# A change to a kernel

A Trainium2 kernel in Tile. Each change is traced through the code before it is run; then its result is given, and at the end why.

## The inputs

From the reference program:

~~~python
D_MODEL = 1024
BATCH = 1
SEQ = 2048
DEPTH = 1
CHUNK = 64
BAND_PREV = 8
BAND = (BAND_PREV + 1) * CHUNK
REL_CLIP = 256
N_REL = REL_CLIP + CHUNK
W_A = D_MODEL // 2
HEAD_A = 64
H_A = W_A // HEAD_A
W_B = D_MODEL // 2
HEAD_B = 64
H_B = W_B // HEAD_B
DECAY_LORA = 64
A_LORA = 64
GATE_LORA = 128
D_FF = 4 * D_MODEL
ATT_COLS = 3 * W_A
RWKV_COLS = 3 * W_B + DECAY_LORA + A_LORA + GATE_LORA
GATE_COLS = 2 * D_MODEL
IN_COLS = ATT_COLS + RWKV_COLS + GATE_COLS
RMS_EPS = 1e-6
GN_EPS = HEAD_B * 1e-5
NEG_INF = -1e30
kernel_name = "chunked_attn_rwkv7_gated_hybrid"
_drawn_inputs = setup_inputs
def setup_inputs(seed: int = 0) -> dict:
    key = jax.random.key(seed)
    ks = jax.random.split(key, 24)
    L = DEPTH
    def nrm(k, shape, scale):
        return jax.random.normal(k, shape, jnp.float32) * scale
    return {
        "x": nrm(ks[0], (BATCH, SEQ, D_MODEL), 1.0),
        "pre_mix_g": 1.0 + nrm(ks[1], (L, D_MODEL), 0.05),
        "w_in": nrm(ks[2], (L, D_MODEL, IN_COLS), D_MODEL ** -0.5),
        "gate_bias": nrm(ks[3], (L, GATE_COLS), 0.1),
        "rel_bias": nrm(ks[4], (L, H_A, N_REL), 0.5),
        "shift_mu": jax.random.uniform(ks[5], (L, RWKV_COLS), jnp.float32),
        "w0": jax.random.uniform(ks[6], (L, W_B), jnp.float32, -5.0, 0.5),
        "w2": nrm(ks[7], (L, DECAY_LORA, W_B), 0.1),
        "a0": nrm(ks[8], (L, W_B), 0.1),
        "a2": nrm(ks[9], (L, A_LORA, W_B), A_LORA ** -0.5),
        "g2": nrm(ks[10], (L, GATE_LORA, W_B), GATE_LORA ** -0.5),
        "k_k": 0.85 + nrm(ks[11], (L, W_B), 0.05),
        "k_a": 1.0 + nrm(ks[12], (L, W_B), 0.05),
        "r_k": nrm(ks[13], (L, H_B, HEAD_B), 0.1),
        "ln_x_w": 1.0 + nrm(ks[14], (L, W_B), 0.05),
        "ln_x_b": nrm(ks[15], (L, W_B), 0.05),
        "proj_a": nrm(ks[16], (L, W_A, D_MODEL), W_A ** -0.5),
        "proj_b": nrm(ks[17], (L, W_B, D_MODEL), W_B ** -0.5),
        "w_out": nrm(ks[18], (L, D_MODEL, D_MODEL), D_MODEL ** -0.5),
        "post_mix_g": 1.0 + nrm(ks[19], (L, D_MODEL), 0.05),
        "pre_ffn_g": 1.0 + nrm(ks[20], (L, D_MODEL), 0.05),
        "w_up": nrm(ks[21], (L, D_MODEL, D_FF), D_MODEL ** -0.5),
        "w_down": nrm(ks[22], (L, D_FF, D_MODEL), D_FF ** -0.5),
        "post_ffn_g": 1.0 + nrm(ks[23], (L, D_MODEL), 0.05),
    }
def setup_inputs(seed=0):
    import zlib
    import numpy as np
    out = dict(_drawn_inputs(seed))
    spreads = {}
    factors = {}
    for name, (base, spread) in spreads.items():
        noise = np.random.default_rng([zlib.crc32(name.encode()), seed]).standard_normal(out[name].shape)
        drawn = base * np.exp(spread * noise) if base else spread * noise
        out[name] = __import__('jax').numpy.asarray(drawn.astype(out[name].dtype))
    for name, factor in factors.items():
        out[name] = (out[name] * factor).astype(out[name].dtype)
    return out
~~~

## The kernel

This version passes the check below. Parts that the changes do not touch are left out, as marked.

~~~python
import math
from contextlib import ExitStack
from itertools import chain
import concourse.bass as bass
import concourse.tile as tile
from concourse import mybir
from concourse.masks import make_identity
F32 = mybir.dt.float32
BF16 = mybir.dt.bfloat16
F32R = mybir.dt.float32r
AF = mybir.ActivationFunctionType
ALU = mybir.AluOpType
AX = mybir.AxisListType
PSUM = bass.MemoryType.PSUM
DRAM = bass.MemoryType.DRAM
P = 128
D = 1024
KB = D // P
FF = 4096
HW = 512
NP = 4
G = 512
GT = G // P
C = 64
# ... lines 25 to 51 left out
    "bk30": 474,
    "bo3": 474,
    "x0": 440,
    "z0": 48, "a0": 48, "ss0": 110, "v0": 110, "bk00": 131, "bk01": 131, "bo0": 131, "at0": 131, "A00": 146, "A01": 146,
    "z1": 146, "a1": 146, "ss1": 227, "v1": 227, "w0": 227, "bk10": 240, "bk11": 240, "bo1": 246, "at1": 240,
    "A10": 258, "A11": 258, "z2": 290, "a2": 290, "w1": 290,
    "ss2": 350, "v2": 350, "bk20": 384, "bk21": 384, "bo2": 390, "at2": 545, "A20": 396, "A21": 396,
    "z3": 404, "a3": 404, "w2": 545, "t10": 440, "ss3": 456, "v3": 474, "t20": 456, "ug0": 470, "ug1": 470,
    "at3": 600, "w3": 600,
    "yt10": 600, "yt11": 600, "t11": 626, "t21": 639, "ug2": 652, "ug3": 652,
}
BANKS = {
    **{f"bk{p}{h}": "r" for p in range(2) for h in range(2)}, "A01": "r", "A11": "r",
# ... lines 65 to 70 stand in the diff
GATE0 = 1536 + 1792
def advance(steps, n=None):
    while n is None or n > 0:
        if next(steps, steps) is steps:
            return
        n = n and n - 1
class Block:
    def __init__(self, tc, a, out):
        self.tc, self.nc, self.a, self.out = tc, tc.nc, a, out
        self.S = a["x"].shape[0]
        self.NG = self.S // G
    def load_raw(self, src, k, n):
        raw = self.wp.tile([P, k, n], F32, tag="raw", name="wraw")
        self.nc.sync.dma_start(raw, src)
        return raw
    def wsplit(self, src, tag, k, n, bufs=2, lower=None):
# ... lines 87 to 89 left out
        hi = w.tile([P, k, n], F32R, tag=tag + "h", bufs=bufs, name="whi")
        lo = w.tile([P, k, n], F32R, tag=tag + "l", bufs=bufs, name="wlo")
        self.split(hi, lo, raw, lower)
        return hi, lo
    def split(self, hi, lo, src, lower=None):
        high = self.high = self.nc.scalar.copy(hi, src)
        lower = lower or self.nc.vector
        self.low = lower.tensor_tensor(lo, src, hi.bitcast(F32), ALU.subtract).ins
        return high.ins
    def mm3(self, ps, terms, by_part=False):
        nc = self.nc
        n, last, mm = 0, 3 * len(terms) - 1, []
        pairs = [((lh, rh), (lh, rl), (ll, rh)) for lh, ll, rh, rl in terms]
        for l, r in chain(*(zip(*pairs) if by_part else pairs)):
            mm.append(nc.tensor.matmul(ps, l, r, start=n == 0, stop=n == last).ins)
            n += 1
        return mm
    def queue_behind(self, ins, first):
        info = mybir.DependencyInfo(mybir.DependencyClass.NoSync, mybir.DependencyReason.DATA)
        self.tc.add_manual_dep(ins, first.name, info, reason="order of TensorE's queue")
    def place(self, mm, n):
        self.places.append((mm.ins, n))
# ... lines 112 to 114 left out
    def bank_of(self, name):
        pool, tag = {"a": (self.pa, "a"), "r": (self.pr, "wus"), "y": (self.py, "y")}[BANKS.get(name, "a")]
        return lambda shape, label: pool.tile(shape, F32, tag=tag, name=label)
    def placed(self):
        for ins, n in self.places:
            self.queue_behind(ins, self.dl[n])
    def w_in(self, col):
        return self.a["w_in"][col // P].rearrange("p (k n) -> p k n", k=KB)
    def follow(self):
        for ins, done in zip((self.high.ins, self.low), self.emptied[-3] if len(self.emptied) > 2 else ()):
            if done is not None:
                self.queue_behind(ins, done.ins)
    def dense(self, col):
        first = bool(self.raws)
        wh, wl = self.wsplit(self.w_in(col), "w", KB, P, lower=self.nc.gpsimd if first else None)
        if first:
            n = 1 - len(self.raws)
            self.queue_behind(self.high.ins, self.highs[n])
        self.follow()
        ps = self.pd.tile([P, G], F32, tag="d", name="psd")
        terms = [(wh[:, k], wl[:, k], self.h[0][:, k], self.h[1][:, k]) for k in range(KB)]
        if first:
            pairs = [(u, h) for u, _, h, _ in terms] + [(v, h) for _, v, h, _ in terms] + [(u, l) for u, _, _, l in terms]
            self.mm = [
                self.nc.tensor.matmul(ps, l, r, start=n == 0, stop=n == len(pairs) - 1).ins
                for n, (l, r) in enumerate(pairs)
            ]
            self.queue_behind(self.mm[0], self.last_idle)
            if self.idle is not None:
                for i in range(BETWEEN):
                    self.queue_behind(self.mm[i + 1], self.idle(1, self.mm[i]))
                self.idle = None
        else:
            self.mm = self.mm3(ps, terms, True)
        self.dl += self.mm
        return ps
    def rstd(self, pool, ssq, scale, eps, post=None):
        nc = self.nc
        v = pool.tile([P, 1], F32, tag="rs_v", bufs=4, name="rs_v")
        v_ins = nc.gpsimd.tensor_scalar(v, ssq, scale, eps, ALU.mult, ALU.add)
        r = pool.tile([P, 1], F32, tag="rs_r", bufs=4, name="rs_r")
        r_ins = nc.gpsimd.tensor_tensor(r, v, self.nhalf[:, 0:1], ALU.pow)
        self.roots = v_ins.ins, r_ins.ins
        if post is not None:
            r2 = pool.tile([P, 1], F32, tag="rs_p", bufs=4, name="rs_p")
            nc.gpsimd.tensor_scalar(r2, r, post, None, ALU.mult)
            r = r2
        return r
    def gain(self, pool, src, name, bufs=1):
        t = pool.tile([P, D], F32, tag="gain", bufs=bufs, name=name)
        self.gained = self.nc.sync.dma_start(t, src[None, :].to_broadcast((P, D))).ins
        return t
    def constants(self, ctx, mixing):
        tc, nc, a = self.tc, self.nc, self.a
        keep = ctx.enter_context(tc.tile_pool(name="const", bufs=1))
        cp = mixing.enter_context(tc.tile_pool(name="mconst", bufs=1, side="right"))
        dp = ctx.enter_context(tc.tile_pool(name="scratch", bufs=1, space=DRAM))
        nrow = sum(n for _, n in ROWS)
        self.cst = cp.tile([P, nrow], F32, name="cst")
        nc.sync.dma_start(self.cst, a["cst"])
        off, at = {}, 0
# ... lines 176 to 179 left out
        self.ident = keep.tile([P, P], F32, name="ident")
        make_identity(nc, self.ident)
# ... lines 182 to 195 left out
        for h in range(2):
            nc.vector.tensor_copy(self.id64[h * C : h * C + C], self.ident[h * C : h * C + C, h * C : h * C + C])
        self.cmat = cp.tile([P, P], F32, name="cmat")
        nc.vector.scalar_tensor_tensor(
            self.cmat, self.bones.bitcast(F32), -1.0 / C, self.ident, op0=ALU.mult, op1=ALU.add
        )
        self.masks = cp.tile([P, 2, C], F32, name="masks")
        for t, op in ((self.masks[:, 1], ALU.is_gt), (self.masks[:, 0], ALU.is_ge)):
            nc.vector.memset(t, 1.0)
            for h in range(2):
                sl = t[h * C : h * C + C]
                nc.gpsimd.affine_select(
                    sl, sl, [[1, C]], op, 0.0, base=0, channel_multiplier=-1
# ... lines 209 to 214 left out
        self.st = [cp.tile([P, C], F32, name=f"st{p}") for p in range(NP)]
        for t in self.st:
# ... lines 217 to 220 left out
        with tc.tile_pool(name="setup", bufs=1, side="right") as sp:
            eye = sp.tile([2, 32, 16], F32, name="eye")
            nc.vector.memset(eye, 1.0)
            nc.gpsimd.affine_select(
                eye, eye, [[1, 32], [-2, 16]], ALU.is_equal, 0.0, base=0, channel_multiplier=-1
# ... lines 226 to 228 left out
            for x in ("w2", "a2"):
                raw2.append(sp.tile([P, HW], F32, name="raw2"+x))
                for h in range(2):
                    nc.sync.dma_start(raw2[-1][h * C : h * C + C], a[x])
            behind = lambda x: self.queue_behind(x.ins, self.last_low)
            for par in range(2):
                r = slice(par * C, par * C + C)
                nc.scalar.copy(self.wh[par], raw2[par])
                o = slice(C - par * C, P - par * C)
                nc.vector.memset(self.wl[par][o].bitcast(F32), 0.0)
                behind(nc.vector.tensor_tensor(
                    self.wl[par][r], raw2[par][r], self.wh[par][r].bitcast(F32), ALU.subtract
# ... lines 241 to 249 left out
        def derived(name, src, n, s1, s2=None):
            t = cp.tile([P, n], F32, name=name)
            if s2 is None:
                nc.vector.tensor_scalar(t, src, s1, None, ALU.mult)
            else:
                nc.vector.tensor_scalar(t, src, s1, s2, ALU.mult, ALU.add)
# ... lines 256 to 286 left out
    def alloc_h(self):
        hi = self.hp.tile([P, KB, G], F32R, tag="hh", name="hh")
        lo = self.hp.tile([P, KB, G], F32R, tag="hl", name="hl")
        return hi, lo
    def first_norm(self, sp, pt):
# ... lines 292 to 294 left out
        for t in range(GT):
            xs.append(sp.tile([P, D], F32, tag="x", bufs=GT, name="x"))
# ... lines 297 to 303 left out
        last = None
        def turn(n, behind=None):
            nonlocal last
            for i in range(n):
# ... lines 308 to 314 left out
                last = mm
# ... lines 316 to 324 left out
        first = self.scaled
# ... lines 326 to 332 left out
    def next_norm(self, g, sp, pt):
        pin, dma = self.tc.keep_in_program_order, self.nc.sync.dma_start
        xs = []
        def load(t):
            xs.append(sp.tile([P, D], F32, tag="x", bufs=2, name="x"))
# ... lines 338 to 381 left out
    def lower(self, ks, behind=None):
        hi, lo = self.h
# ... lines 384 to 391 left out
        ps = self.dense(RW0 + blk * P)
# ... lines 393 to 396 left out
        self.emptied.append((nc.scalar.activation(out, ps, AF.Copy, scale=self.omu[:, blk : blk + 1]), None))
# ... lines 398 to 402 left out
    def lora_wa(self, g):
        nc, lp = self.nc, self.lp
        rows = [slice(0, C), slice(C, P)]
# ... lines 406 to 408 left out
        self.lo = []
        for par in range(2):
# ... lines 411 to 416 left out
        ps = self.bank_of("za"[par] + str(p))([P, G], ("ps_z", "ps_a")[par])
# ... lines 418 to 430 left out
        nc.scalar.activation(lg, lg, AF.Tanh, scale=0.5)
# ... lines 432 to 434 left out
    def rwkv_pre(self, g, p, rp, NA, out, between):
        nc = self.nc
        pc = slice(p * P, (p + 1) * P)
        col = slice(p, p + 1)
# ... lines 439 to 466 left out
        nc.scalar.activation(Ei, cum, AF.Exp, scale=-1.0)
# ... lines 468 to 473 left out
        nc.scalar.activation(sq, k, AF.Square, scale=self.kk[:, col])
        pss = self.bank_of(f"ss{p}")([P, GT, 2], "ps_ss")
# ... lines 476 to 485 left out
        for par in range(2):
# ... lines 487 to 496 left out
        nc.scalar.activation(tk, ta, AF.Identity, scale=self.hka[:, col], bias=self.c1[:, col])
# ... lines 498 to 502 left out
        for par in range(2):
            rw = slice(par * C, par * C + C)
# ... lines 505 to 541 left out
        for h in range(2):
            cs = slice(h * 4, h * 4 + 4)
            pst = self.bank_of(f"bk{p}{h}")([P, 4, 2, C], "ps_bk")
# ... lines 545 to 559 left out
        for h in range(2):
            bank = self.bank_of(f"A{p}{h}")
            both = [bank([P, 4, P], "ps_A") for _ in range(2)]
            for j in range(4):
                c = h * 4 + j
                for par, psA in enumerate(both):
                    rw = slice(par * C, par * C + C)
# ... lines 567 to 579 left out
        for par in range(2):
# ... lines 581 to 614 left out
        for par in range(2):
# ... lines 616 to 618 left out
        for par in range(2):
            nc.gpsimd.tensor_copy(XT[par * C : par * C + 32, :, :, 0:32], XD[par * C : par * C + 32])
        self.X1, self.XT, self.Z = X1, XT, XZ[:, 1]
    def rwkv_blocks(self, Rs, b):
        nc, X1, XT = self.nc, self.X1, self.XT
        first, second = [], []
        Z = self.Z
        parts = [(slice(r, r + 32), slice(r + 32, r + C)) for r in (0, C)]
        ps = self.pa.tile([P, 2, NC, 32], F32, tag="a", name="ps_t1")
# ... lines 628 to 633 left out
        for lo, hi in parts:
            nc.scalar.copy(Z[hi], ps[hi])
        ps = self.pa.tile([P, 2, NC, 32], F32, tag="a", name="ps_t2")
# ... lines 637 to 643 left out
        for lo, hi in parts:
# ... lines 645 to 647 left out
    def rwkv_turn(self, p, AR):
        nc = self.nc
        rows = [slice(0, C), slice(C, P)]
        WA = self.xp.tile([P, NC, 2, C], F32, tag="WA", name="WA")
        ps = self.bank_of(f"at{p}")([P, 4, P], "ps_at")
# ... lines 653 to 656 left out
        for par in range(2):
# ... lines 658 to 660 left out
    def rwkv_values(self, p, R):
        nc = self.nc
        SV, BR, WA = (R[x] for x in ("SV", "BR", "WA"))
        rows = [slice(0, C), slice(C, P)]
        ps = self.bank_of(f"w{p}")([P, NC, C], "ps_w")
        for c in range(NC):
            for par in range(2):
                ow = rows[1 - par]
# ... lines 669 to 672 left out
    def rwkv_trans(self, b, Rs):
        nc, xp = self.nc, self.xp
        rows = [slice(0, C), slice(C, P)]
        halves = [slice(0, 4), slice(4, 8)]
        banks = ((self.pa, "a"), (self.pr, "wus"))
        for q, R in enumerate(Rs):
            XT, WA, SV = (R[x] for x in ("XT", "WA", "SV"))
            GT = R["GT"] = xp.tile([P, NC, C], F32, tag="GT", name="GT")
# ... lines 681 to 693 left out
        for q, R in enumerate(Rs):
            AR, SV, GT, BR = (R[x] for x in ("AR", "SV", "GT", "BR"))
            pool, tag = banks[q]
            TQ = R["TQ"] = xp.tile([P, NC, 2, C], F32, tag="TQ", name="TQ")
            for h, cs in enumerate(halves):
                ps = pool.tile([P, 4, 2, C], F32, tag=tag, name="ps_tq")
                for j in range(4):
                    c = h * 4 + j
                    for par in range(2):
                        nc.tensor.matmul(
                            ps[rows[par], j], GT[rows[par], c], BR[rows[par], c, par, 0:2], start=True, stop=True
                        )
                nc.vector.tensor_tensor(
                    TQ[:, cs, 0], ps[:, :, 0], self.id64[:, None, :].to_broadcast((P, 4, C)), ALU.add
                )
                nc.vector.tensor_tensor(TQ[:, cs, 1], ps[:, :, 1], AR[:, 0, cs], ALU.add)
            Y = R["Y"] = self.py.tile([P, NC, C], F32, tag="y", name="ps_y")
            for c in range(NC):
                for par in range(2):
                    nc.tensor.matmul(Y[rows[par], c], BR[:, c, par, 1], SV[:, c, par], start=c == 0, stop=False)
            S0 = R["S0"] = xp.tile([P, NC, C], F32, tag="GT", name="S0")
            ps = self.pa.tile([P, NC, C], F32, tag="a", name="ps_s0")
            for c in range(NC):
                for par in range(2):
                    nc.tensor.matmul(ps[rows[par], c], BR[:, c, par, 0], SV[:, c, par], start=True, stop=True)
            nc.vector.tensor_tensor(S0, ps, R["gC"][:, :, None].to_broadcast((P, NC, C)), ALU.mult)
            R["ST"] = xp.tile([P, NC - 1, C], F32, tag="ST", name="ST")
            yield
    def rwkv_chunk(self, p, c, R):
        nc = self.nc
        TQ, ST, Y = (R[x] for x in ("TQ", "ST", "Y"))
        S = self.st[p] if c == 0 else ST[:, c - 1]
        ps = self.pr.tile([P, C], F32, tag="wus", name="ps_st")
        rows = [slice(0, C), slice(C, P)]
        for r in rows:
            mm = nc.tensor.matmul(ps[r], TQ[r, c, 0], S[r], start=True, stop=True)
            if r.start == 0:
                self.pin(mm, f"st{p}{c}")
        for r in rows:
            nc.tensor.matmul(Y[r, c], TQ[r, c, 1], S[r], start=False, stop=c == NC - 1)
        nc.vector.scalar_tensor_tensor(
            ST[:, c] if c < NC - 1 else self.st[p], ps, R["gC"][:, c : c + 1], R["S0"][:, c],
            op0=ALU.mult, op1=ALU.add,
        )
    def rwkv_post(self, p, R):
        nc = self.nc
        pc = slice(p * P, (p + 1) * P)
        col = slice(p, p + 1)
# ... lines 742 to 745 left out
        nc.vector.tensor_reduce(var, yq, AX.X, ALU.add)
        nc.gpsimd.tensor_scalar(var, var, 1.0 / C, GN_EPS, ALU.mult, ALU.add)
# ... lines 748 to 750 left out
        nc.vector.tensor_tensor(yn, Y, rs[:, :, None].to_broadcast((P, NC, C)), ALU.mult)
# ... lines 752 to 756 left out
        for h in range(2):
            ps = self.pr.tile([C, 4, P], F32, tag="wus", name="ps_yt")
            for j in range(4):
                mm = nc.tensor.transpose(ps[:, j], yn[:, h * 4 + j], self.ident)
                if j == 0:
                    self.pin(mm, f"yt{p}{h}")
            cs = slice(h * 4, h * 4 + 4)
            nc.scalar.activation(
                yf3[0:C, cs], ps[:, :, 0:C], AF.Identity, scale=self.gw[0:C, col], bias=self.gb[0:C, col]
            )
            nc.scalar.activation(
                yf3[C:P, cs], ps[:, :, C:P], AF.Identity, scale=self.gwo[:, col], bias=self.gbo[:, col]
            )
        self.tc.keep_in_program_order(nc.vector.tensor_tensor(yf, yf, bv, ALU.add))
        ps = self.py.tile([P, G], F32, tag="y", name="ps_g")
        mm = self.mm3(ps, [(*(x[:, pc] for x in self.g2), *self.lg)])
        if f"g{p}" in PINS:
            self.places.append((mm[0], PINS[f"g{p}"]))
        nc.vector.tensor_tensor(yf, yf, ps, ALU.mult)
        nc.gpsimd.dma_start(self.yd[p], yf)
    def gate(self, i):
        nc = self.nc
        ps = self.dense(GATE0 + i * P)
        t = self.sp.tile([P, G], F32, tag="gate", bufs=2, name="gate")
        self.emptied.append((nc.scalar.activation(t, ps, AF.Tanh, scale=0.5, bias=self.hgb[:, i : i + 1]), None))
        nc.scalar.dma_start(self.gd[i], t)
    def phase_rwkv(self, g, quads):
        tc = self.tc
        with ExitStack() as ctx:
            def pool(name, bufs, **kw):
                return ctx.enter_context(tc.tile_pool(name=name, bufs=bufs, reuse_waits="tile", **kw))
            rp = pool("rw", 3)
# ... lines 789 to 793 left out
            self.pa = pool("rwpa", 2, space=PSUM)
            self.pr = pool("rwpr", 2, space=PSUM)
            self.py = pool("rwpy", 2, space=PSUM)
# ... lines 797 to 855 left out
            def load(b):
                sums.append(next(quads)(b))
# ... lines 858 to 872 left out
            load([self.tmp("cmb") for _ in range(4)])
            ops = chain(*sums)
            for i in range(19):
                advance(rec, 1)
                if i == 1:
                    load([self.tmp("cmb") for _ in range(4)])
# ... lines 879 to 886 left out
            advance(sums[-1], 2)
            gate()
            advance(sums[-1], 2)
            post = [self.rwkv_post(2 + q, nxt[q]) for q in range(2)]
            for p in post:
                advance(p, 1)
            gate(LAST)
            for p in post:
                advance(p)
            gate(2 * KB)
            self.placed()
    def recurrence(self, b, Rs):
        for c in range(NC):
# ... lines 900 to 905 stand in the diff
        first, lastg = g == 0, g == self.NG - 1
        KK = ap.tile([P, 2, 2, G], F32R, tag="KK", name="KK")
        VV = ap.tile([P, 2, GT, 2, 2, C], F32R, tag="VV", name="VV")
        if not first:
# ... lines 910 to 938 stand in the diff
        for t in range(GT):
            nc.scalar.copy(VV[:, 1, t, :, 0], pv4[:, t])
            nc.vector.tensor_tensor(VV[:, 1, t, :, 1], pv4[:, t], VV[:, 1, t, :, 0].bitcast(F32), ALU.subtract)
        if not lastg:
            nc.gpsimd.dma_start(self.kc[p], KK[:, :, 1].bitcast(F32))
            nc.gpsimd.dma_start(self.vc[p], VV[:, 1].bitcast(F32))
        self.finish(p - 1)
        advance(beside, 1)
# ... lines 947 to 1008 stand in the diff
            return
        nc, ap = self.nc, self.ap
        ya, sm = self.unscaled.pop(p)
# ... lines 1012 to 1018 stand in the diff
        nc.vector.tensor_tensor(ya, ya, ps, ALU.mult)
        self.split(self.ya[0][:, p], self.ya[1][:, p], ya)
        self.low_of_last = self.low
    def build_bias(self, sp, dp, behind):
        nc = self.nc
        self.skew = dp.tile([8, P * 769], F32, name="skew")
        band = self.band = dp.tile([8, 768], F32, name="band")
        ext = sp.tile([8, 768], F32, name="ext")
        nc.sync.dma_start(ext[:, 383:703], self.a["rel_rev"])
        nc.gpsimd.memset(ext[:, 703:768], 0.0)
        behind(nc.vector.tensor_scalar(ext[:, 383:703], ext[:, 383:703], -1.0, None, ALU.mult))
        nc.vector.tensor_copy(ext[:, 0:383], ext[:, 383:384].to_broadcast((8, 383)))
# ... lines 1031 to 1045 left out
    def load_bias(self, h):
        nc = self.nc
        t = self.ap.tile([P, 640], F32, tag="bias", name="bias")
        rows = self.skew[h][0 : P * 768].rearrange("(q m) -> q m", m=768)
        nc.sync.dma_start(t, rows[:, 127 : 127 + 640])
        return t
    def bias_corners(self):
        far = self.tmp("far", (P, C))
        self.nc.gpsimd.memset(far, -NEG)
        rows = self.skew[:, 0 : P * 768].rearrange("h (q m) -> q h m", m=768)
        for q, c in ((slice(0, C), 127 + 576), (slice(C, P), 127)):
            self.nc.sync.dma_start(rows[q, :, c : c + C], far[q, None, :].to_broadcast((C, 8, C)))
    def phase_attention(self, g):
        tc, nc = self.tc, self.nc
        self.yctx = ExitStack()
        yp = self.yctx.enter_context(tc.tile_pool(name="ya", bufs=1, side="right", reuse_waits="tile"))
        self.ya = self.alloc_y(yp)
        yp.tile([P, 120], F32, tag="pad", bufs=1, name="pad")
        self.bp = self.yctx.enter_context(tc.tile_pool(name="br", bufs=2, side="right", reuse_waits="tile"))
        with ExitStack() as ctx:
# ... lines 1066 to 1086 stand in the diff
            self.ap.tile([P, 80], F32, tag="pad", bufs=1, name="pad")
            y = self.load_y()
            self.finish(NP - 1)
            for i in range(KB):
                nc.gpsimd.dma_start(self.md[i], self.branch(y, 1, i))
    def alloc_y(self, yp):
        return [yp.tile([P, NP, G], F32R, tag="y" + x, bufs=1, name="y" + x) for x in "hl"]
    def load_y(self):
        nc, ap = self.nc, self.ap
        hi, lo = [ap.tile([P, NP, G], F32R, tag=t, name="y" + x) for t, x in (("KK", "h"), ("VV", "l"))]
        for p in range(NP):
            y = ap.tile([P, G], F32, tag=("y", "vf")[p % 2], bufs=1, name="yraw")
            nc.sync.dma_start(y, self.yd[p])
            self.split(hi[:, p], lo[:, p], y)
        return hi, lo
    def branch(self, y, br, i):
# ... lines 1103 to 1110 left out
        ps = self.pd.tile([P, G], F32, tag="d", name="ps_p")
        self.mm3(ps, [(wh[:, k], wl[:, k], y[0][:, k], y[1][:, k]) for k in range(NP)])
        self.emptied.append((None, nc.vector.scalar_tensor_tensor(t, t, 1.0, ps, op0=ALU.add, op1=ALU.mult)))
        return t
    def phase_merge(self, g, o, op, between, beside):
        tc, nc, a = self.tc, self.nc, self.a
        with ExitStack() as ctx:
            e = ctx.enter_context
            cp = e(tc.tile_pool(name="mgc", bufs=1, reuse_waits="tile"))
            po = e(tc.tile_pool(name="mgpo", bufs=4, space=PSUM, reuse_waits="tile"))
# ... lines 1121 to 1123 left out
            for i in range(KB):
                mb = self.bp.tile([P, G], F32, tag="mb", bufs=3, name="mb")
                nc.sync.dma_start(mb, self.md[i])
                t = self.branch(self.ya, 0, i)
                nc.vector.tensor_tensor(t, t, mb, ALU.add)
                self.merged = self.split(mh[:, i], ml[:, i], t)
            self.yctx.close()
            for n in range(2):
                ps = [po.tile([P, 512], F32, tag="o", name="ps_o") for _ in range(GT)]
                for k in range(KB):
# ... lines 1134 to 1136 left out
                    for t in range(GT):
                        ts = slice(t * P, (t + 1) * P)
                        for j, (l, r) in enumerate(((mh, wh), (mh, wl), (ml, wh))):
# ... lines 1140 to 1146 left out
                ns = slice(n * 512, (n + 1) * 512)
                for t in range(GT):
                    sq = op.tile([P, 512], F32, tag="sqo", bufs=2, name="sqo")
                    squares = nc.scalar.activation(sq, ps[t], AF.Square, accum_out=self.ssq[:, g, t, n : n + 1])
                    scaled = nc.vector.tensor_tensor(o[t][:, ns], ps[t], gp[:, ns], ALU.mult)
                if n == 0:
                    self.banks = squares.ins, scaled.ins
            advance(between)
    def residual(self, g, mp, bank):
        nc = self.nc
        for t in range(GT):
            ts = slice(t * P, (t + 1) * P)
# ... lines 1159 to 1163 left out
            nc.gpsimd.tensor_tensor(s[:, 0:1], s[:, 0:1], s[:, 1:2], ALU.add)
            r = self.rstd(mp, s[:, 0:1], 0.25 / D, RMS_EPS, post=0.5)
            nc.vector.scalar_tensor_tensor(x, o, r, x, op0=ALU.mult, op1=ALU.add)
            nc.gpsimd.dma_start(self.x1[g][ts], x)
            ssq = mp.tile([P, 1], F32, tag="ssqo", bufs=4, name="ssq2")
            nc.scalar.activation(o, x, AF.Square, accum_out=ssq)
            r = self.rstd(mp, ssq, 1.0 / D, RMS_EPS)
            self.queue_behind(nc.scalar.activation(o, x, AF.Copy, scale=r).ins, self.copied)
            yield
            for h in range(2):
                ps = bank()
                for j in range(4):
                    k = h * 4 + j
                    nc.tensor.transpose(ps[:, j], o[:, k * P : (k + 1) * P], self.ident)
                f = mp.tile([P, 4, P], F32, tag="hf", bufs=2, name="hf")
                g2 = self.g2c[:, h * 4 : h * 4 + 4, None].to_broadcast((P, 4, P))
                nc.vector.tensor_tensor(f, ps, g2, ALU.mult)
                nc.gpsimd.dma_start(self.ht[g][:, h * 4 : h * 4 + 4, ts], f)
            yield
    def combine(self, b, load, store):
# ... lines 1184 to 1187 left out
        for n, (o, x, y) in enumerate(((0, 1, 0), (1, 3, 1), (3, 3, 0), (2, 2, 3))):
            self.tc.keep_in_program_order(nc.vector.tensor_tensor(b[o], b[x], b[y], ALU.subtract))
# ... lines 1190 to 1194 left out
    def combinations(self, half):
        dma = self.nc.gpsimd.dma_start
        KH = KB // 2
        g0, g1 = (self.ht[2 * half + i] for i in range(2))
        for k in range(KH):
            src = (g0[:, k], g1[:, k], g0[:, KH + k], g1[:, KH + k])
            yield lambda b, get=dma, src=src, k=k: self.combine(
                b, lambda i, t: get(t, src[i]), lambda i, t: dma(self.td[half][:, i, k], t)
            )
    def down_combinations(self):
        dma = self.nc.gpsimd.dma_start
        rows = self.a["w_down"].rearrange("(i j p) (h n) -> i j h p n", j=2, p=P, h=2)
        for i in range(FF // P // 2):
            yield lambda b, get=dma, i=i: self.combine(
                b, lambda c, t: get(t, rows[i, c // 2, c % 2]), lambda c, t: dma(self.wd[c][i // 2][:, i % 2], t)
            )
    def load_in_order(self, dst, src):
        self.tc.keep_in_program_order(self.nc.sync.dma_start(dst, src))
# ... lines 1213 to 1215 left out
    def split_here(self, hi, lo):
        high = self.nc.scalar.copy(hi, lo.bitcast(F32))
        self.nc.vector.tensor_tensor(lo, lo.bitcast(F32), hi.bitcast(F32), ALU.subtract)
        return high.ins
    def first_half(self, g, bp):
        bh, bl = self.b1 = [bp.tile([P, KB, G], F32R, tag="b" + x, name="b" + x) for x in "hl"]
        for k in range(0, KB, 2):
            ks = slice(k, k + 2)
            self.nc.sync.dma_start(bl[:, ks].bitcast(F32), self.ht[g][:, ks])
            high = self.split_here(bh[:, ks], bl[:, ks])
            self.queue_behind(high, self.second if g else self.merged)
            yield
    def phase_up(self, half, zp, rp, cb, pn, early):
        tc, nc, a = self.tc, self.nc, self.a
        KH = KB // 2
        lo4, hi4 = slice(0, KH), slice(KH, KB)
        with ExitStack() as ctx:
            e = ctx.enter_context
            tb = e(tc.tile_pool(name="ht", bufs=1, reuse_waits="tile"))
            up = e(tc.tile_pool(name="up", bufs=1, reuse_waits="tile"))
            late = e(tc.tile_pool(name="ops2", bufs=1, side="right", reuse_waits="tile"))
            sp = e(tc.tile_pool(name="ops", bufs=1, side="right", reuse_waits="tile"))
# ... lines 1238 to 1242 left out
            T = {
                n: [tb.tile([P, KH, G], F32R, name=n + x) for x in "hl"] for n in ("t4", "b22", "t1", "t3", "t2")
            }
            def operands():
                td, g1 = self.td[half], self.ht[2 * half + 1]
                for n, src in (
                    ("t2", td[:, 3]), ("t3", td[:, 1]), ("t1", td[:, 0]), ("b22", g1[:, hi4]), ("t4", td[:, 2])
                ):
                    h, l = T[n]
                    for k in (0, 2):
                        ks = slice(k, k + 2)
                        nc.sync.dma_start(l[:, ks].bitcast(F32), src[:, ks])
                        self.queue_behind(self.split_here(h[:, ks], l[:, ks]), copied)
# ... lines 1256 to 1264 left out
            def parts(src, tag, n):
                pool = sp if tag in ("a1", "s12") else late
                hl = [pool.tile([P, n, P], F32R, tag=tag + x, name=tag + x) for x in "hl"]
                self.cast = self.split(*hl, src)
                return [[x[:, i : i + KH] for x in hl] for i in range(0, n, KH)]
            def hidden(dst, src, x):
                nc.vector.tensor_tensor(dst, src, x, ALU.add)
                self.relu = nc.scalar.activation(dst, dst, AF.Relu).ins
                nc.scalar.activation(dst, dst, AF.Square)
            def keep(q, i, src):
                nc.gpsimd.dma_start(self.xd[q][i // 2][:, i % 2], src)
            def first(i, src):
# ... lines 1277 to 1280 left out
            def sums(i, x):
                for o, l, r, op in ((3, X[:, 2], X[:, 1], ALU.add), (4, X[:, 3], x, ALU.subtract),
                                    (5, x, X[:, 2], ALU.subtract), (6, X[:, 0], X[:, 4], ALU.subtract)):
# ... lines 1284 to 1286 left out
            for i in range(early):
                A11, A12 = parts(load(2 * i), ("a1", "s12", "s3", "a1", "s3", "s12", "s3", "a1")[i], KB)
# ... lines 1289 to 1296 left out
            last = None
            for i in range(FF // P // 2):
# ... lines 1299 to 1337 left out
                last = i, x
            sums(*last)
    def phase_down(self, half, zp, rp, cb, pn, beside_of):
# ... lines 1341 to 1343 left out
        with ExitStack() as ctx:
            e = ctx.enter_context
            cp = e(tc.tile_pool(name="ffu", bufs=1, reuse_waits="tile"))
            op = e(tc.tile_pool(name="ffo", bufs=2, side="right", reuse_waits="tile"))
            bp = e(tc.tile_pool(name="ffb", bufs=2, side="right", reuse_waits="tile"))
            ring = e(tc.tile_pool(name="ring", bufs=2, side="right", reuse_waits="tile"))
            pt = e(tc.tile_pool(name="ffp", bufs=2, space=PSUM, reuse_waits="tile"))
# ... lines 1351 to 1355 left out
            c0, c1 = slice(0, G), slice(G, D)
# ... lines 1357 to 1406 left out
            def final(t):
# ... lines 1408 to 1412 left out
                rows = slice(g * G + ts.start, g * G + ts.stop)
# ... lines 1414 to 1424 left out
                for n in (1, 0):
                    ns = slice(n * G, (n + 1) * G)
                    scaled = nc.vector.scalar_tensor_tensor(
# ... lines 1428 to 1470 left out
    def run(self):
        tc, e = self.tc, None
        with ExitStack() as ctx, ExitStack() as mixing:
# ... lines 1474 to 1479 left out
            self.hp = e(tc.tile_pool(name="h", bufs=1))
            with tc.tile_pool(name="p0", bufs=2, reuse_waits="tile") as sp, \
                 tc.tile_pool(name="p0p", bufs=4, space=PSUM, reuse_waits="tile") as pt:
# ... lines 1483 to 1485 left out
            for g in range(self.NG):
                self.phase_rwkv(g, sums)
                self.phase_attention(g)
                with ExitStack() as c:
                    cmb = c.enter_context(tc.tile_pool(name="p1", bufs=1, reuse_waits="tile"))
                    if g + 1 == self.NG:
                        cmb.tile([P, 4 * G], F32, tag="pad", name="pad")
                    sp = c.enter_context(tc.tile_pool(name="p0", bufs=2, reuse_waits="tile"))
                    if g + 1 < self.NG:
                        sp.tile([P, 32], F32, tag="pad", bufs=1, name="pad")
                    pt = c.enter_context(tc.tile_pool(name="p0p", bufs=2, space=PSUM, reuse_waits="tile"))
                    op = c.enter_context(tc.tile_pool(name="mo", bufs=1, reuse_waits="tile"))
                    if g + 1 == self.NG:
                        cmb = c.enter_context(tc.tile_pool(name="p2", bufs=1, reuse_waits="tile"))
# ... lines 1500 to 1507 left out
            zp = e(tc.tile_pool(name="z", bufs=2, reuse_waits="tile"))
            bp = e(tc.tile_pool(name="b", bufs=1, reuse_waits="tile"))
            rp = e(tc.tile_pool(name="raw", bufs=4, side="right", reuse_waits="tile"))
            cb = e(tc.tile_pool(name="cb", bufs=3, side="right", reuse_waits="tile"))
            pn = e(tc.tile_pool(name="ffpd", bufs=4, space=PSUM, reuse_waits="tile"))
# ... lines 1513 to 1533 left out
ROWS = [
# ... lines 1535 to 1537 left out
def layout(inputs):
# ... lines 1539 to 1548 left out
    rows = [np.asarray(inputs[name])[0].reshape(n, P) for name, n in ROWS]
# ... lines 1550 to 1566 left out
~~~

## The check

Each version is built for the chip and then run in the instruction-level simulator with its race detector on. The run must end, and the outputs must be finite and agree with the reference within bounds. A version can fail by a data race, a semaphore race, a deadlock, NaN or inf, wrong values, a read of memory that it has not written, or a refusal by the build. The simulator fills memory that was never written with NaN and refuses most reads of bytes that still belong to an earlier tile. Tile gives a tile its slot at its first write; tiles of one tag take their slots in the order in which the code first writes them, while other ready work may be reordered; a deadlock over slots is found when the kernel is built.

## Change 1, to the kernel above

~~~diff
--- before.py
+++ after.py
@@ -65,6 +65,7 @@
     "at0": "y", "z1": "y", "a1": "y", "w0": "y", "at1": "y", "w1": "y",
     "bk20": "r", "bk21": "r", "at2": "a", "w2": "a", "A21": "r", "at3": "a", "w3": "a", "bo1": "y", "bo2": "y", "z3": "y", "a3": "y",
 }
+SCB, PTB = 4, 4
 DEC = math.exp(-0.5)
 ATT0 = 0
 RW0 = 1536
@@ -900,6 +901,9 @@
             for q in range(2):
                 self.rwkv_chunk(2 * b + q, c, Rs[q])
             yield
+    def turned(self, name):
+        t = self.psc.tile([P, 1024], F32, tag="s", name=name)
+        return t[:, 0:512].rearrange("p (j q) -> p j q", q=P)
     def att_pair(self, g, p, beside):
         nc, ap = self.nc, self.ap
         rows = [slice(0, C), slice(C, P)]
@@ -910,29 +914,22 @@
             nc.sync.dma_start(KK[:, :, 0].bitcast(F32), self.kc[p])
             nc.sync.dma_start(VV[:, 0].bitcast(F32), self.vc[p])
         ps = self.dense(ATT0 + p * P)
-        QA = ap.tile([P, 2, G], F32R, tag="QA", name="QA")
-        QB = ap.tile([P, 2, G], F32R, tag="QB", name="QB")
-        for par in range(2):
-            rw, ow = rows[par], rows[1 - par]
-            nc.scalar.activation(QA[rw, par], ps[rw], AF.Copy, scale=-0.125)
-            act = nc.scalar.activation(QB[ow, par], ps[rw], AF.Copy, scale=-0.125)
-            for dst in (QB[rw, par], QA[ow, par]):
-                dve = nc.vector.scalar_tensor_tensor(
-                    dst, ps[rw], -0.125, QA[rw, par].bitcast(F32), op0=ALU.mult, op1=ALU.subtract
-                )
+        QQ = ap.tile([P, 2, G], F32R, tag="QQ", name="QQ")
+        act = nc.scalar.activation(QQ[:, 0], ps, AF.Copy, scale=-0.125)
+        dve = nc.vector.scalar_tensor_tensor(
+            QQ[:, 1], ps, -0.125, QQ[:, 0].bitcast(F32), op0=ALU.mult, op1=ALU.subtract
+        )
         self.emptied.append((act, dve))
         ps = self.dense(ATT0 + HW + p * P)
-        for par in range(2):
-            rw, ow = rows[par], rows[1 - par]
-            act = nc.scalar.copy(KK[rw, par, 1], ps[rw])
-            dve = nc.vector.tensor_tensor(KK[ow, par, 1], ps[rw], KK[rw, par, 1].bitcast(F32), ALU.subtract)
+        act = nc.scalar.copy(KK[:, 0, 1], ps)
+        dve = nc.vector.tensor_tensor(KK[:, 1, 1], ps, KK[:, 0, 1].bitcast(F32), ALU.subtract)
         self.emptied.append((act, dve))
         ps = self.dense(ATT0 + 2 * HW + p * P)
         vf = ap.tile([P, G], F32, tag="vf", bufs=1, name="vf")
         copied = nc.scalar.copy(vf, ps)
         self.emptied.append((copied, None))
         self.copied = copied.ins
-        pst = self.pt.tile([P, GT, P], F32, tag="t", name="ps_vt")
+        pst = self.turned("ps_vt")
         for t in range(GT):
             nc.tensor.transpose(pst[:, t], vf[:, t * P : (t + 1) * P], self.ident)
         pv4 = pst.rearrange("p t (e d) -> p t e d", d=C)
@@ -947,62 +944,59 @@
         ya = ap.tile([P, G], F32, tag="ya", name="ya")
         sm = ap.tile([P, 2 * GT], F32, tag="sm", name="sm")
         self.unscaled[p] = ya, sm
-        for par in range(2):
-            pv = self.pv.tile([P, 2, 2 * P], F32, tag="pv", name="ps_pv")
-            bias = self.load_bias(2 * p + par)
-            Kv = KK[:, par].rearrange("p h n -> p (h n)")
-            for half in range(2):
-                PTh, PTl = self.pts[self.npt % 2]
-                self.npt += 1
-                for b in range(2):
-                    qb = half * 2 + b
-                    k0 = qb * P if not first else G
-                    n = (qb + 5) * P - k0
-                    s0 = 640 - n
-                    h1 = (n // 2) if n > 512 else n
-                    pss = self.psc.tile([P, 1024], F32, tag="s", name="ps_s")
-                    c0 = 512 - h1 if n > 512 else 0
-                    qs = slice(qb * P, (qb + 1) * P)
-                    for lo_, w in ((0, h1), (h1, n - h1)):
-                        if not w:
-                            continue
-                        for i, q in enumerate((QA, QB)):
-                            nc.tensor.matmul(
-                                pss[:, c0 + lo_ : c0 + lo_ + w], q[:, par, qs],
-                                Kv[:, k0 + lo_ : k0 + lo_ + w], start=i == 0, stop=i == 1,
-                            )
-                    sc = ap.tile([P, 640], F32, tag="sc", name="sc")
-                    mn = ap.tile([P, 1], F32, tag="mn", bufs=4, name="mn")
-                    least = nc.vector.tensor_tensor_reduce(
-                        sc[:, 0:n], bias[:, s0:640], pss[:, c0 : c0 + n], 1.0, 3.0e38,
-                        ALU.add, ALU.min, mn,
+        bias = [self.load_bias(2 * p + h) for h in range(2)]
+        Kv = [KK[:, x].rearrange("p h n -> p (h n)") for x in range(2)]
+        for qb in range(GT):
+            k0 = qb * P if not first else G
+            n = (qb + 5) * P - k0
+            s0, nk = 640 - n, n // P
+            qs = slice(qb * P, (qb + 1) * P)
+            pss = [self.psc.tile([P, 1024], F32, tag="s", name="ps_s") for _ in range(2)]
+            cuts = ((0, n),) if n <= 512 else ((0, n // 2), (n // 2, n))
+            c0 = 512 - n // 2 if n > 512 else 0
+            for lo_, up in cuts:
+                for i in range(3):
+                    for h in range(2):
+                        nc.tensor.matmul(
+                            pss[h][:, c0 + lo_ : c0 + up], QQ[rows[h], i == 1, qs],
+                            Kv[i == 2][rows[h], k0 + lo_ : k0 + up], start=i == 0, stop=i == 2,
+                        )
+            parts = []
+            for h in range(2):
+                sc = ap.tile([P, 640], F32, tag="sc", bufs=SCB, name="sc")
+                mn = ap.tile([P, 1], F32, tag="mn", bufs=4, name="mn")
+                least = nc.vector.tensor_tensor_reduce(
+                    sc[:, 0:n], bias[h][:, s0:640], pss[h][:, c0 : c0 + n], 1.0, 3.0e38,
+                    ALU.add, ALU.min, mn,
+                )
+                if p and qb + h == 0:
+                    self.queue_behind(self.low_of_last, least.ins)
+                col = h * GT + qb
+                nc.scalar.activation(
+                    sc[:, 0:n], sc[:, 0:n], AF.Exp, scale=-1.0, bias=mn, accum_out=sm[:, col : col + 1]
+                )
+                last = self.psc.tile([P, 1024], F32, tag="s", name="ps_pt")
+                pst = last[:, 0:640].rearrange("p (j q) -> p j q", q=P)
+                for j in range(nk):
+                    nc.tensor.transpose(pst[:, j], sc[:, j * P : (j + 1) * P], self.ident)
+                hi, lo = (ap.tile([P, 5, P], F32R, tag="P" + x, bufs=PTB, name="PT" + x) for x in "hl")
+                nc.scalar.copy(hi[:, 0:nk], pst[:, 0:nk])
+                nc.vector.tensor_tensor(lo[:, 0:nk], pst[:, 0:nk], hi[:, 0:nk].bitcast(F32), ALU.subtract)
+                parts.append((hi, lo))
+            pv = last[:, 640:896].rearrange("p (e q) -> p e q", q=P)
+            for h in range(2):
+                terms = [(x, j) for x in parts[h] for j in range(nk)]
+                for i, (x, j) in enumerate(terms):
+                    kb = k0 // P + j
+                    st = VV[:, kb // GT, kb % GT, h].rearrange("p s d -> p (s d)")
+                    nc.tensor.matmul(
+                        pv[:, h], st, x[:, j], start=i == 0, stop=i == len(terms) - 1
                     )
-                    if p and par + qb == 0:
-                        self.queue_behind(self.low_of_last, least.ins)
-                    col = par * GT + qb
-                    nc.scalar.activation(
-                        sc[:, 0:n], sc[:, 0:n], AF.Exp, scale=-1.0, bias=mn, accum_out=sm[:, col : col + 1]
-                    )
-                    nk = n // P
-                    pst = self.pt.tile([P, 5, P], F32, tag="t", name="ps_pt")
-                    for j in range(nk):
-                        nc.tensor.transpose(pst[:, j], sc[:, j * P : (j + 1) * P], self.ident)
-                    kt0 = b + 5 - nk
-                    hv = PTh[:, kt0 : kt0 + nk, b * P : (b + 1) * P]
-                    lv = PTl[:, kt0 : kt0 + nk, b * P : (b + 1) * P]
-                    nc.scalar.copy(hv, pst[:, 0:nk])
-                    nc.vector.tensor_tensor(lv, pst[:, 0:nk], hv.bitcast(F32), ALU.subtract)
-                kts = [kt for kt in (5, 0, 1, 2, 3, 4) if not first or half * 2 + kt >= GT]
-                terms = [(x, kt) for x in (PTh, PTl) for kt in kts]
-                for i, (x, kt) in enumerate(terms):
-                    kb = half * 2 + kt
-                    st = VV[:, kb // GT, kb % GT, par].rearrange("p s d -> p (s d)")
-                    nc.tensor.matmul(pv[:, half], st, x[:, kt], start=i == 0, stop=i == len(terms) - 1)
-            pvf = pv.rearrange("p h q -> p (h q)")
-            y2 = ap.tile([C, G], F32, tag="y2", bufs=1, name="y2")
-            nc.scalar.copy(y2, pvf[C:P])
-            nc.vector.tensor_tensor(ya[rows[par]], pvf[0:C], y2, ALU.add)
-            if par == 0:
+            y2 = ap.tile([C, 2, P], F32, tag="y2", bufs=2, name="y2")
+            nc.scalar.copy(y2, pv[C:P])
+            for h in range(2):
+                nc.vector.tensor_tensor(ya[rows[h], qs], pv[0:C, h], y2[:, h], ALU.add)
+            if qb == 1:
                 advance(beside, 1)
     def finish(self, p):
         if p < 0:
@@ -1012,7 +1006,7 @@
         nc.vector.reciprocal(sm, sm)
         each = ap.tile([P, GT, 2, C], F32, tag="each", bufs=1, name="each")
         nc.scalar.copy(each, sm.rearrange("p (e q) -> p q e", q=GT)[:, :, :, None].to_broadcast((P, GT, 2, C)))
-        ps = self.pv.tile([P, GT, P], F32, tag="pv", name="ps_rb")
+        ps = self.turned("ps_rb")
         for qb in range(GT):
             nc.tensor.transpose(ps[:, qb], each[:, qb].rearrange("p e d -> p (e d)"), self.ident)
         ps = ps.rearrange("p q n -> p (q n)")
@@ -1066,21 +1060,12 @@
             e = ctx.enter_context
             self.ap = e(tc.tile_pool(name="at", bufs=2, reuse_waits="tile"))
             pp = e(tc.tile_pool(name="atp", bufs=1, reuse_waits="tile"))
-            self.psc = e(tc.tile_pool(name="atps", bufs=1, space=PSUM, reuse_waits="tile"))
-            self.pt = e(tc.tile_pool(name="atpt", bufs=1, space=PSUM, reuse_waits="tile"))
-            self.pv = e(tc.tile_pool(name="atpv", bufs=2, space=PSUM, reuse_waits="tile"))
-            self.pts, self.npt = [], 0
-            for i in range(2):
-                t = [pp.tile([P, 6, 2 * P], F32R, name=f"PT{x}{i}") for x in "hl"]
-                for y in t:
-                    nc.gpsimd.memset(y[:, 0, P : 2 * P].bitcast(F32), 0.0)
-                    nc.gpsimd.memset(y[:, 5, 0:P].bitcast(F32), 0.0)
-                self.pts.append(t)
+            self.psc = e(tc.tile_pool(name="atps", bufs=3, space=PSUM, reuse_waits="tile"))
             self.unscaled = {}
             beside = iter(())
             if g:
                 beside = self.residual(
-                    g - 1, pp, lambda: self.pv.tile([P, 4, P], F32, tag="pv", name="ps_ht")
+                    g - 1, pp, lambda: self.turned("ps_ht")
                 )
             for p in range(NP):
                 self.att_pair(g, p, beside)
~~~

### Trace

1. Hunks in order.
- Constants `SCB, PTB = 4, 4`: slot counts for tags "sc", "Ph", "Pl".
- New `turned`: a `[P, 1024]` fp32 tile of tag "s" in `self.psc`, first 512 columns used.
- `QA`, `QB` become `QQ` (high, low in dim 1); `KK` dim 1 becomes high, low instead of head.
- `ps_vt` moves from `self.pt` to tag "s".
- Score loop: `qb` outside, heads inside; two `pss` tiles, K=64 matmuls on `rows[h]`; `last` holds `pst` and `pv`; per-block `hi`, `lo`; smaller `y2`; `advance` moves to `qb == 1`.
- `ps_rb` moves to tag "s".
- Pools `atpt`, `atpv`, the `pts` tiles and their memsets go; `atps` gets `bufs=3`; `ps_ht` moves to tag "s".

2. PSUM space. A `[P, 1024]` fp32 tile is 4 KiB per partition, two banks; three slots are 6 banks. The old pools held 2 (`atps`) + 2 (`atpt`, `[P, 5, P]` = 2560 bytes) + 2 (`atpv`, two slots of 2 KiB) = 6 banks. The count is equal.

3. SBUF space, bytes per partition. Removed: `pts` 4 × 6 × 256 × 4 = 24576; one of `QA`/`QB` 2 × 4096 = 8192; old `y2` 2048. Sum 34816. Added: "Ph", "Pl" 8 × 2560 = 20480; two more "sc" slots 5120; `y2` 2 × 1024 = 2048. Sum 27648. The footprint shrinks by 7168.

4. Do the slots of tag "s" deadlock? First-write order per `qb`: `pss[0]`, `pss[1]`, `last` of h=0, `last` of h=1.
- `pss[0]`, `pss[1]` take two slots; both are fully written before any reader.
- `last` of h=0 takes the third; it is freed after the copy to `hi` and the subtraction into `lo`.
- `last` of h=1 needs a fourth allocation; `pss[0]` is free once `tensor_tensor_reduce` of h=0 has run, which needs only `bias[0]`, "sc" and "mn" slots.
- At `qb+1`, `pss[0]` needs the slot of `pss[1]` or `last` h=0; neither release waits on later TensorE work.
- `ps_vt`, `ps_rb`, `ps_ht` are each written and read before the next tile in program order. `residual` yields only after the reads of `ps`.
No cycle forms. "bias" has 2 slots and two live tiles; the next pair's loads wait for `qb = 3` of this pair, which does not depend on them. "Ph"/"Pl" need two live, have four.

5. The line `queue_behind(self.low_of_last, least.ins)` delays the low split of `finish(p - 1)` behind the first reduce. That split reads `ya` in SBUF, not `ps_rb`; `ps_rb` is released by `tensor_tensor(ya, ya, ps, ALU.mult)`, so no "s" slot hangs on this edge. For p=3, `finish(NP - 1)` adds no such edge.

6. Indices, g=0: `k0 = 512`; `qb=0`: n=128, `s0`=512, nk=1; `qb=3`: n=512, one cut (0,512), `c0`=0, nk=4. For g>0: n=640, cuts (0,320),(320,640), `c0`=192; columns 192–512 lie in bank 0 and 512–832 in bank 1. Each cut starts with `start=i == 0` in its own bank. `Kv` reaches at most 384+640 = 1024, its width.

7. Are score values right? Terms: i=0 Qhi·Khi, i=1 Qlo·Khi, i=2 Qhi·Klo. The dropped lo·lo term is also absent in `mm3`. The indices `i == 1`, `i == 2` are Python bools equal to 0 or 1; the lines of the tile's indexing are not printed. Both operands start at partition 0 or 64, fp32r, K=64, widths 128 to 512. `KK[:, :, 1]` goes to `self.kc[p]` and comes back as `KK[:, :, 0]` with the same shape, so the new layout round-trips; for g=0 the unwritten half (columns below 512) is never addressed.

8. Do row tiles collide? The Trainium skill, "PSUM — Partial Sum Buffer", states that TensorE writes from different row tiles must not hit one bank at once. Head 0 writes `pss[0]`, head 1 writes `pss[1]`; both are live together, hence in different banks. A later transpose into a reused slot follows that slot's VectorE reader, which waited for the matmuls.

9. `pst` and `pv` in `last`. `pst[:, j]` covers columns 128j to 128j+128: j=0..3 in bank 0, j=4 in bank 1 at 512–640. `pv` is columns 640–896, also bank 1, of the h=1 tile, since `last` keeps its final binding. Is bank 1 written by TensorE while ScalarE or VectorE reads `pst[:, 4]`? The h=0 `pv` matmuls read only `parts[0]`, so no data dependence holds them behind the h=1 copies. Both accesses are in one tile, and Tile serializes same-bank pairs of two engines within a tile, so the matmuls wait for `nc.scalar.copy(hi...)` and the subtraction. For g=0, nk ≤ 4 and `pst` stays in bank 0.

10. Written-bits in bank 1. The same skill page says a starting matmul clears the bits of the whole bank, not the data, and that matmuls complete in program order.
- Group `pv[:, 0]`: start at i=0, 2·nk terms; then group `pv[:, 1]` starts, clearing bits and leaving the finished sum of `pv[:, 0]` readable.
- Could the start of group 1 be scheduled into the middle of group 0? Its first term needs `hi` of h=1. For g>0, step 9 already holds group 0 behind the h=1 `hi` and `lo`, so both groups are ready together and group 0 comes first in the code. For g=0, group 0 does not wait for the h=1 copies, but both groups write one bank of the one tile `last`, where Tile gives two TensorE instructions queue order, and group 0 comes first in the code. The old code also wrote `pv[:, half]` groups in one bank, though its second group became ready much later.
- The transpose j=4 precedes group 0 through the readers of step 9.

11. Values of `pv`. `kb = k0 // P + j`: g=0 gives 4..7; g>0, `qb=3` gives 3..7, so `kb // GT` ≤ 1. `st` is `[128, 128]` with Vhi and Vlo side by side, giving rows 0–63 and 64–127; `y2 = pv[C:P]` and `pv[0:C, h] + y2[:, h]` sum them. The add has one PSUM input and one SBUF input, output on `rows[h]`, as columns `qs`. Only `hi[:, 0:nk]` is read, so the removed memsets are not needed. `sm` column `h * GT + qb` matches `"p (e q) -> p q e"` in `finish`. All of `ya` is written after `qb=3`.

12. `advance(beside, 1)` still runs twice per pair, 8 in all, equal to the 2 × GT yields of `residual`. In `finish`, `ps.rearrange("p q n -> p (q n)")` merges a contiguous 512-column view.

13. Weighing. No fault is certain: space, slots, indices and values all close. The riskiest new access is the `pv` accumulation at `last[:, 640:896]`, sharing bank 1 with `pst[:, 4]`; it is closed by being cut from the same tile `last`, which Tile orders per bank, and by `start=i == 0` per head in code order. Residual risks are a builder refusal of bool indices or K=64 fp32r operands. The forecast is a pass.

Verdict before the run: it passes the check (chance of passing: 66 in 100).

### Result

The version passed the check.

## Why change 1 passed

A near version failed with a data race:

~~~text
PsumBankConflict: PSUM bank conflict (core 0): PE WRITE(ps_s_8147) and the earlier PE WRITE(ps_s_8147) both use PSUM bank 3, partitions 0-31, and nothing orders them: the earlier instruction is PE instruction #4184 and engine PE is only synchronized with PE instructions through #4179. PSUM collision: two Tensor Engine matmuls from different row tiles (stationary operands at SBUF partitions 64 and 0, tiling mode 64x128) write the same PSUM bank quadrant (partitions 0-127 and 0-127) without ordering. The PE array runs different row tiles of one tiling mode concurrently; on trn2 this is NRT error 1004 (PSUM_COLLISION) at 4 or more fp32 columns per matmul and silently wrong sums at 1-2 columns.
[cut]
~~~

From that version to this one (the hunks that bear on the fault; 6 others are left out):

~~~diff
--- before.py
+++ after.py
@@ -66,8 +66,4 @@
     "bk20": "r", "bk21": "r", "at2": "a", "w2": "a", "A21": "r", "at3": "a", "w3": "a", "bo1": "y", "bo2": "y", "z3": "y", "a3": "y",
 }
-ORDERS = (
-    ("0a", "1a") * 3,
-    ("0a", "1b", "1b", "0a", "1b", "0a", "1a", "0b", "1a", "0b", "1a", "0b"),
-)
 SCB, PTB = 4, 4
 DEC = math.exp(-0.5)
@@ -953,20 +952,14 @@
             s0, nk = 640 - n, n // P
             qs = slice(qb * P, (qb + 1) * P)
-            pss = self.psc.tile([P, 1536], F32, tag="s", name="ps_s")
-            base = (0, 1024) if n <= 512 else (128, 768)
-            cuts = {"a": (slice(0, n),) * 2} if n <= 512 else {
-                "a": (slice(0, 384), slice(n - 384, n)), "b": (slice(384, n), slice(0, n - 384)),
-            }
-            done = {}
-            for x in ORDERS[n > 512]:
-                h, cut = int(x[0]), x[1]
-                i = done[x] = done.get(x, -1) + 1
-                w = cuts[cut][h]
-                nc.tensor.matmul(
-                    pss[:, base[h] + w.start : base[h] + w.stop], QQ[rows[h], i == 1, qs],
-                    Kv[i == 2][rows[h], k0 + w.start : k0 + w.stop], start=i == 0, stop=i == 2,
-                )
-            if qb % 2 == 0:
-                pv = self.pv.tile([P, 2, 2 * P], F32, tag="pv", name="ps_pv")
+            pss = [self.psc.tile([P, 1024], F32, tag="s", name="ps_s") for _ in range(2)]
+            cuts = ((0, n),) if n <= 512 else ((0, n // 2), (n // 2, n))
+            c0 = 512 - n // 2 if n > 512 else 0
+            for lo_, up in cuts:
+                for i in range(3):
+                    for h in range(2):
+                        nc.tensor.matmul(
+                            pss[h][:, c0 + lo_ : c0 + up], QQ[rows[h], i == 1, qs],
+                            Kv[i == 2][rows[h], k0 + lo_ : k0 + up], start=i == 0, stop=i == 2,
+                        )
             parts = []
             for h in range(2):
@@ -974,5 +967,5 @@
                 mn = ap.tile([P, 1], F32, tag="mn", bufs=4, name="mn")
                 least = nc.vector.tensor_tensor_reduce(
-                    sc[:, 0:n], bias[h][:, s0:640], pss[:, base[h] : base[h] + n], 1.0, 3.0e38,
+                    sc[:, 0:n], bias[h][:, s0:640], pss[h][:, c0 : c0 + n], 1.0, 3.0e38,
                     ALU.add, ALU.min, mn,
                 )
@@ -1069,12 +1061,10 @@
             self.ap = e(tc.tile_pool(name="at", bufs=2, reuse_waits="tile"))
             pp = e(tc.tile_pool(name="atp", bufs=1, reuse_waits="tile"))
-            self.psc = e(tc.tile_pool(name="atps", bufs=1, space=PSUM, reuse_waits="tile"))
-            self.pt = e(tc.tile_pool(name="atpt", bufs=1, space=PSUM, reuse_waits="tile"))
-            self.pv = e(tc.tile_pool(name="atpv", bufs=1, space=PSUM, reuse_waits="tile"))
+            self.psc = e(tc.tile_pool(name="atps", bufs=3, space=PSUM, reuse_waits="tile"))
             self.unscaled = {}
             beside = iter(())
             if g:
                 beside = self.residual(
-                    g - 1, pp, lambda: self.pt.tile([P, 4, P], F32, tag="t", name="ps_ht")
+                    g - 1, pp, lambda: self.turned("ps_ht")
                 )
             for p in range(NP):
~~~

The exposed place is the score matmuls. `QQ[rows[h], i == 1, qs]` starts at partition 0 for head 0 and 64 for head 1, so the heads are different row tiles, both writing all 128 output partitions. The rule is in the Trainium skill, "PSUM — Partial Sum Buffer": different row tiles must not write one bank at the same time, and software must order them. The message agrees.

The near version put both heads in one tile, `self.psc.tile([P, 1536], ...)`. For n = 640, `base = (128, 768)` gives head 0 columns 128–768 and head 1 columns 768–1408. Cut "b" is columns 512–768 for head 0 and 768–1024 for head 1: disjoint columns of the tile's middle bank. `ORDERS` only spaced them in the queue, with only a "0a" and a "1a" between the last "1b" and the first "0b". The middle bank is the only bank of the tile that both heads write, so a "1b" and a "0b" are the pair in the message, which names `ps_s_8147` twice, with stationary operands at partitions 64 and 0.

This version writes `pss = [self.psc.tile([P, 1024], ...) for _ in range(2)]`. The two tiles are live together, so head h owns its two banks, and `bufs=3` on `atps` supplies the slots. The kernel before the change was safe because `q[:, par, qs]` spanned all 128 partitions, one row tile.

The trace in hindsight. Step 8 decided it: one `pss` tile per head, hence separate banks, which is the line the near version lacks. Step 13 ranked the `pv` accumulation in `last` as riskiest; the near run points to the score matmuls of step 8 instead.

Step 7 rested on unprinted indexing code and on the unprinted shape of `self.kc`. The pass settles that the builder accepts the bool indices and the 64-partition fp32r operands, that tag "s" does not deadlock with three slots, and that this build's schedule gave right `pv` sums in the simulator. A chip run: not run.

To carry over. When a change cuts matmul operands to 64 partitions starting at 0 and 64, work out the PSUM bank of every output column range and check that the two row tiles never write the same bank quadrant without ordering; disjoint columns and spacing in the queue do not order them, a PSUM tile per row tile separates them.
